# A change to a kernel

A Trainium2 kernel in raw Bass. Each change is traced through the code before it is run; then its result is given, and at the end why.

## The inputs

From the reference program:

~~~python
D_MODEL = 1024
BATCH = 1
SEQ = 512
DEPTH = 2
CHUNK = 64
N_MIXERS = 2
N_RWKV = (DEPTH + 1) // 2
N_MLSTM = DEPTH // 2
EPS = 1e-6
NEG = -1e30
RW_HEAD = 64
RW_HEADS = D_MODEL // RW_HEAD
LORA_W = 64
LORA_A = 64
LORA_G = 160
RW_SEGS = (D_MODEL, LORA_W, D_MODEL, D_MODEL, LORA_A, LORA_G)
RW_IN = sum(RW_SEGS)
GN_EPS = 64e-5
ML_HEADS = 8
ML_QK = D_MODEL // 2 // ML_HEADS
ML_V = D_MODEL // ML_HEADS
ML_QKW = 2 * ML_HEADS * ML_QK
ML_VW = ML_HEADS * ML_V
ML_IN = ML_QKW + 2 * ML_VW + 2 * ML_HEADS
CONV_W = 4
GATE_CAP = 15.0
D_FF = -(-(8 * D_MODEL) // (3 * 256)) * 256
N_RET_LAYERS = (DEPTH + 1) // 2
N_MLA_LAYERS = DEPTH // 2
ROPE_BASE = 10000.0
NORM_EPS = 1e-6
RET_HEADS = 4
RET_QK_DIM = D_MODEL // RET_HEADS
RET_V_DIM = 2 * RET_QK_DIM
RET_WIDTH = RET_HEADS * RET_V_DIM
RET_CHUNK = 128
MLA_HEADS = 16
MLA_NOPE = 128
MLA_ROPE = 64
MLA_V = 128
Q_LORA = 3 * D_MODEL // 4
KV_LORA = D_MODEL // 4
MLA_WIDTH = MLA_HEADS * MLA_V
Q_BLOCK = 128
PLE_DIM = 256
def setup_inputs(seed=0):
    out = dict(first_inputs(seed))
    for name, value in second_inputs(seed + 1).items():
        if name != "x":
            out[name + "_2"] = value
    return out
def setup_inputs(seed=0):
    import zlib
    import numpy as np
    out = dict(_drawn_inputs(seed))
    spreads = {}
    factors = {'rw_w2': 8.0,
     'rw_a0': 7.294,
     'rw_k_k': 6.302,
     'rw_k_a': 4.843,
     'rw_gn_w': 5.672,
     'rw_gn_b': 7.45,
     'ml_conv_b': 8.0,
     'ml_b_i': 23.401,
     'ml_hn_w': 4.421,
     'post_norm_g_2': 2.753,
     'ret_gn_g_2': 3.352,
     'mla_q_norm_g_2': 5.86,
     'mla_kv_norm_g_2': 3.603}
    for name, (base, spread) in spreads.items():
        noise = np.random.default_rng([zlib.crc32(name.encode()), seed]).standard_normal(out[name].shape)
        drawn = base * np.exp(spread * noise) if base else spread * noise
        out[name] = __import__('jax').numpy.asarray(drawn.astype(out[name].dtype))
    for name, factor in factors.items():
        out[name] = (out[name] * factor).astype(out[name].dtype)
    return out
~~~

## The kernel

This version passes the check below. Parts that the changes do not touch are left out, as marked.

~~~python
from contextlib import ExitStack
import numpy as np
import concourse.bass as bass
from concourse import mybir
F32 = mybir.dt.float32
F32R = mybir.dt.float32r
I32 = mybir.dt.int32
ALU = mybir.AluOpType
ACT = mybir.ActivationFunctionType
AX_X = mybir.AxisListType.X
P = 128
T = 512
D = 1024
KD = D // P
# ... lines 15 to 23 left out
ML_HEADS, ML_QK, ML_V, CONV_W, GATE_CAP = 8, 64, 128, 4, 15.0
# ... lines 25 to 41 left out
        self.sem, self.n = sem, 0
# ... lines 43 to 60 left out
class Chip:
    def __init__(self, nc, ctx, io):
# ... lines 63 to 77 left out
        self.ident = self.keep("ident", [P, P])
# ... lines 79 to 86 left out
        self.bank = [ctx.enter_context(nc.psum_tensor(f"bank{n}", [P, 512], F32)) for n in range(8)]
# ... lines 88 to 144 left out
    def keep_warm(self, pe, n, bank=7):
        for _ in range(n):
            pe.matmul(self.bank[bank][:, 0:P], self.ident[:, :], self.ones[:, :], start=True, stop=True)
# ... lines 148 to 157 left out
    def pe_features(self, pe, b0, u0, n, kt, rhs, before=None, split=None):
# ... lines 159 to 200 left out
    def pe_tokens(self, pe, b0, u0, n, kt, lhs, before=None, split=None, between=None):
# ... lines 202 to 236 left out
    def pe_long(self, pe, b0, u0, tiles, halves, kt, rhs, before=None, split=None):
# ... lines 238 to 273 left out
    def __init__(self, chip, b0, n, offset=None):
# ... lines 275 to 293 left out
    def wait(self, pe, b, i=0):
        pe.wait_ge(self.rest.sem, self.rest.of(self.place(b)) + 4 * i)
# ... lines 296 to 299 left out
    def __init__(self, chip, src, dst, tiles, gain, shift=None, bank=4, rstd=None, squares=None,
                 high=None, low=None, rooted=False):
# ... lines 302 to 305 left out
        self.gain, self.shift, self.bank = gain, shift, chip.bank[bank]
# ... lines 307 to 353 left out
        sem = self.scaled[0] if self.shift or self.high else self.normed[0]
# ... lines 355 to 372 left out
    def wait(self, eng, k):
        eng.wait_ge(self.normed[0], self.normed[1] + k + 1)
# ... lines 375 to 377 left out
    def __init__(self, chip, name, results, tally=None):
        tally = tally or chip.step_tally()
        self.name, self.sem, self.base = name, tally.sem, tally.take(results)
# ... lines 381 to 385 left out
        self.sem = tally.sem
# ... lines 387 to 391 left out
        chip.entries[chip.phase] = self
class Tail:
# ... lines 394 to 403 left out
        chip.tail = self
# ... lines 405 to 425 left out
    def tensor(self, pe):
# ... lines 427 to 438 left out
        for j in range(T // P):
            mm = pe.matmul(c.bank[5][:, tok(j)], self.cols[:, j:j + 1].to_broadcast([P, P]), c.ident[:, :],
# ... lines 441 to 473 left out
        chip.entries[chip.phase] = self
    def parts(self, k):
        return self.high(k), self.low(k)
    def wait(self, pe, k):
        pe.wait_ge(self.rest.sem, self.rest.of(k))
# ... lines 479 to 488 left out
        chip.tail = self
# ... lines 490 to 492 left out
        nxt, S = self.next(), len(self.scales)
# ... lines 494 to 501 left out
        nxt, S = self.next(), len(self.scales)
# ... lines 503 to 514 left out
        S = len(self.scales)
# ... lines 516 to 545 left out
CHUNK = 64
NC_ = T // CHUNK
SEGS = ("r", "k", "v", "w", "a", "g")
MIX_ROW = {"r": 0, "w": 1, "k": 2, "v": 3, "a": 4, "g": 5}
class Rwkv:
    def __init__(self, chip):
# ... lines 552 to 556 left out
        self.r, self.k, self.v, self.cum, self.nkk, self.kb = (self.all[:, n, :, :] for n in range(6))
        self.bsum = chip.keep("rw_bsum", [P, T])
        self.sgl = chip.keep("rw_sgl", [P, 2, T])
        chip.floor = chip.top
def head_group(n):
    return slice(32 * (n % 4), 32 * (n % 4) + 32)
def sum_heads(chip, pe, out, n, products, cols=slice(0, T)):
# ... lines 564 to 566 left out
def spread_heads(chip, pe, out, n, rows):
    g, col = head_group(n), 32 * (n % 4) + 2 * (n // 4)
    for h in range(2):
        mm = pe.matmul(out[h * HEAD:(h + 1) * HEAD, :], chip.ident[g, col + h:col + h + 1].to_broadcast([32, HEAD]),
                       rows[g, :], start=True, stop=True)
    return mm
def rwkv_project(chip):
    chip.limit = SBUF
# ... lines 575 to 588 left out
    raw = {"r": f.nkk, "k": f.kb, "w": f.nkk, "a": chip.x, "v": v_mix, "g": f.kb}
# ... lines 590 to 844 left out
    def vector(dve):
# ... lines 846 to 905 left out
        def key(n):
            dve.wait_ge(kk_spread.sem, kk_spread.of(n))
            dve.scalar_tensor_tensor(out=f.nkk[:, n, :], in0=f.k[:, n, :], scalar=chip.v("k_k")[:, n:n + 1],
# ... lines 909 to 923 left out
        for n in range(KD):
# ... lines 925 to 931 left out
            dve.scalar_tensor_tensor(out=f.kb[:, n, :], in0=f.nkk[:, n, :], scalar=-1.0, in1=f.kb[:, n, :],
# ... lines 933 to 964 left out
    def __init__(self, chip, name, per, pairs=KD):
        self.per = per
        self.step = Step(chip, "ch_" + name, per * pairs)
        self.sem = self.step.sem
    def wait(self, eng, p, k=None):
        eng.wait_ge(self.sem, self.step.of(p * self.per + (self.per - 1 if k is None else k)))
def rwkv_chunks(chip):
    f = chip.rwkv
    nc = chip.nc
    NS = 2 * (NC_ // 2)
    half_pairs = KD // 2
    low_top = chip.top
    chip.top = chip.x_offset
    SC = [chip.keep("scores_0", [P, 2, NC_, 3 * CHUNK])]
    BK = [chip.keep("keys", [P, NC_, 2 * CHUNK])]
    assert chip.top <= chip.x_offset + KD * T * 4
    chip.top = low_top
    SC.append(chip.keep("scores_1", [P, 2, NC_, 3 * CHUNK]))
    UV = [chip.keep(f"u_v_{n}", [P, NC_, 2, CHUNK]) for n in range(2)]
    slots = [chip.ring_offset + 4 * SLOT * n for n in range(SLOTS)]
    ada_slots = [chip.over("ada_slot", [P, 2, D], F32, slots[n]) for n in (1, 3)]
    W = chip.keep("w_rows", [P, NS, CHUNK])
    X1, Y1, Tm = (chip.keep(n, [P, NS, CHUNK]) for n in ("inv", "inv_t", "step_t"))
    ends = chip.keep("chunk_decay", [P, KD, NC_])
    assert chip.top <= SBUF - 8 * SLOT
    SC.append(chip.over("scores_2", [P, 2, NC_, 3 * CHUNK], F32, slots[2]))
    BK.append(chip.over("keys_1", [P, NC_, 2 * CHUNK], F32, slots[2]))
    UV.append(chip.over("u_v_2", [P, NC_, 2, CHUNK], F32, slots[2] + 24 * NC_ * CHUNK))
    e, en = chip.keep("decay", [P, NC_, CHUNK + 1]), chip.keep("growth", [P, NC_, CHUNK])
# ... lines 994 to 996 left out
    Lm = [Lm0, chip.over("level", [P, NS, CHUNK], F32, slots[0] + 8 * NC_ * CHUNK)]
# ... lines 998 to 1007 left out
    s_mm, masked = per("s_mm", 4), per("masked", 4)
# ... lines 1009 to 1015 left out
    inv_in = [per(f"inv_in_{n}", 32) for n in range(2)]
    zeros_out = Step(chip, "ch_zeros_out", 32)
    t1_mm, t1_out, t2_mm, t2_out = per("t1_mm", 1), per("t1_out", 1), per("t2_mm", 1), per("t2_out", 1)
    x1_mm, x1_out, y1_mm, y1_out = per("x1_mm", 1), per("x1_out", 1), per("y1_mm", 1), per("y1_out", 1)
    y2_mm, y2_out = per("y2_mm", 1), per("y2_out", 1)
    wu_mm, u_out, w_out = per("wu_mm", 2), per("u_out", 4), per("w_out", 2)
    no_mm, n_out, o_out = per("no_mm", 2), per("n_out", 1), per("o_out", 1)
    gr_mm, g_out, r_add = per("gr_mm", 2), per("g_out", 2), per("r_add", 2)
    US = 2 * (NC_ - 1)
    gs_mm, os_mm = per("state_mm", 1, US - 2), per("state_out_mm", 1, US)
    base, grew, state = per("state_base", 1, US - 2), per("state_grew", 1, US - 2), per("state", 1, US)
    os_out, summed, late = per("state_out", 1, US - 4), per("state_summed", 1, US - 2), per("state_late", 1, 4)
    f.sq_done = per("state_square", 1, NC_ - 1)
    b_g = chip.take_blocks(1)
    b_o = b_g + 1
    f.o_rounded, f.o_rest = Step(chip, "rw_o_rounded", 2), Step(chip, "rw_o_rest", 8)
    gate_mm, spread_mm, bonus = per("gate_mm", 1), per("bonus_spread", 1), per("bonus", 1)
    gate_out, biased, gated = per("gate_out", 1), per("bonus_biased", 1), per("bonus_gated", 1)
    ada_in, ada_sum = [per(f"ada_in_{s}", 16, KD + 1) for s in range(2)], per("ada_sum", 1, 2 * KD + 1)
    f.row_sums, f.last_merged = ada_sum, y1_out
    ada_biased, ada_one_plus = Step(chip, "ada_biased", 1), Step(chip, "ada_one_plus", 1)
    def rows(h):
        return slice(64 * h, 64 * h + 64)
    def row_slot(t):
        return ada_slots[t >= ROWS_EARLY][:, t % 2, :]
    def row_weights(t):
        if t < 2 * KD:
            return chip.io["first"][6 + t // 2, :, t % 2 * D:(t % 2 + 1) * D]
        return chip.io["gains"][0, 0, 0, :, t - 2 * KD, :]
    def row_column(t):
        return 3 * KD + t if t < 2 * KD else t
    def bank(n, w):
        return chip.bank[n][:, :].rearrange("p (q w) -> p q w", w=w)
    def systems(buf, p):
        return buf[:, p, :].rearrange("p (s n) -> p s n", n=CHUNK)
    def chunk(c):
        return slice(c * CHUNK, (c + 1) * CHUNK)
    def system(h, c):
        return 4 * h + c // 2
    def keys_of(p):
        return BK[1 if p == 1 else 0]
    def first_bank(p):
        return 0 if p == 1 else 4
    def rows_bank(p):
        return 7 if p == 1 else 5
    def outer_at(p):
        return {KD - 2: 4, KD - 1: 0}.get(p, 6)
    def new_at(p):
        return 6 if p == KD - 2 else 0
    def gains_at(p):
        return 6 if p == KD - 1 else 2
    def gate_at(n):
        return 6 if n and n % 2 == 0 else 4
    def square(ap):
        return ap[:, 0:256].rearrange("p (i j) -> p i j", j=16)
    def scores_of(p, par):
        return SC[p % 3][rows(par), :, par:NC_:2, :].rearrange("p h c n -> p (h c) n")
    ROWS_EARLY = 8
    ROWS_AT = (0, 0, 0, 1, 1, 1, 1, 2)
    LOADS_AT = (0, 0, 0, 1, 1, 0, 0, 0)
    def tensor(pe):
        def scores(p, part):
            for n in range(4):
                c = 4 * part + n
                for h in range(2):
                    mm = pe.matmul(chip.bank[first_bank(p) + 2 * part + h][:, n * P:(n + 1) * P]
                                   .rearrange("p (a t) -> p a t", a=2), keys_of(p)[rows(h), c, :], f.all[rows(h), 0:5:4, p, chunk(c)], start=True, stop=True)
                    if n == 3:
                        mm.then_inc(s_mm.sem, 1)
        def both(at_, mm_of, steps):
            for n in range(4):
                for h in range(2):
                    for par in range(2):
                        mm = mm_of(at_, par, h, 2 * n + par)
            mm.then_inc(steps.sem, 1)
        def to(bank_, par, h, c):
            return bank(bank_, CHUNK)[rows(par), system(h, c), :]
        def keys(p):
            for c in range(NC_):
                mm = pe.transpose(chip.bank[first_bank(p) + 2 + c // 4][:, (c % 4) * P:(c % 4 + 1) * P], keys_of(p)[:, c, :],
# ... lines 1096 to 1106 stand in the diff
            pe.matmul(values_out[0:64, 3 * P:], f.v[:, p, chunk(7)], chip.k("centring"), start=True, stop=True)
            pe.matmul(values_out[64:P, 3 * P:], f.v[:, p, chunk(0)], chip.k("centring"), start=True, stop=True)\
              .then_inc(av_mm.sem, 1)
        def outer(p, part):
            h = part
            for n in range(4):
                for par in range(2):
                    s = system(h, 2 * n + par)
                    mm = pe.matmul(chip.bank[outer_at(p) + part][rows(par), n * P:(n + 1) * P]
                                   .rearrange("p (a t) -> p a t", a=2),
                                   Y1[rows(par), s, :], f.all[rows(par), 1:4:2, p, chunk(s)], start=True, stop=True)
            mm.then_inc(wu_mm.sem, 1)
        def first_product(q):
            X = XY[q % 2]
            inv_in[0].wait(pe, q)
            level.wait(pe, q, 1)
            if 1 < q:
                g_out.wait(pe, min(q - 2, KD - 3))
                r_add.wait(pe, min(q - 2, KD - 3))
            both(2, lambda k, par, h, c: pe.matmul(
                to(k, par, h, c), Lm[q % 2][rows(par), system(h, c), :], X[rows(par), 0, system(h, c), :],
                start=True, stop=True), t1_mm)
        def rows_and_new_values(q):
            y2_out.wait(pe, q)
            bk_out.wait(pe, min(q + 2, KD - 1))
            if q >= KD - 2:
                a_out.wait(pe, KD - 1)
                r_out.wait(pe, KD - 1)
            outer(q, 0)
# ... lines 1136 to 1142 stand in the diff
            for n in range(2):
                for c in range(NC_):
                    for h in range(2):
                        keys_t, uv = SC[q % 3][:, h, c, 0:CHUNK], UV[q % 3][:, c, h, :]
                        reads = SC[q % 3][:, h, c, CHUNK:2 * CHUNK]
                        mm = pe.matmul(bank(new_at(q) + n, CHUNK)[rows(h), c, :], keys_t if n == 0 else uv,
# ... lines 1149 to 1154 stand in the diff
                for h in range(2):
                    for par in range(2):
                        c = 2 * n + par
                        mm = pe.matmul(chip.bank[gains_at(q) + par][rows(h), n * P:(n + 1) * P],
                                       W[rows(par), system(h, c), :], SC[q % 3][rows(par), h, c, 0:P],
                                       start=True, stop=True)
                        if n == 3 and h == 1:
                            mm.then_inc(gr_mm.sem, 1)
        w_gate = chip.ring[:, b_g % SLOTS, :].rearrange("p (j n) -> p j n", j=2)
        def gate_part(n, part):
            k = (slice(0, P), slice(0, LORA_G - P))[part]
            mm = pe.matmul(chip.bank[gate_at(n) + 1][:, :], w_gate[k, part, n * P:(n + 1) * P], f.sgl[k, part, :],
                           start=(part == 0), stop=(part == 1))
            if part:
                mm.then_inc(gate_mm.sem, 1)
        def bonus_spread(n):
            spread_heads(chip, pe, chip.bank[gate_at(n)][:, :], n, f.bsum).then_inc(spread_mm.sem, 1)
        def gate_tile(n):
            gate_part(n, 0)
            gate_part(n, 1)
            bonus_spread(n)
        def new_rows(n):
            v_out.wait(pe, n)
            both(rows_bank(n), lambda k, par, h, c: pe.matmul(
                to(k, par, h, c), SC[n % 3][rows(1 - par), h, c, 2 * CHUNK:3 * CHUNK],
                UV[n % 3][rows(1 - par), c, h, :], start=True, stop=True), r_mm)
        def all_scores(n):
            keyed.wait(pe, n)
            scores(n, 0)
            scores(n, 1)
# ... lines 1185 to 1191 stand in the diff
            inv_in[1].wait(pe, q)
            both(0, lambda k, par, h, c: pe.matmul(
                to(k, par, h, c), X[rows(par), 1, system(h, c), :], Tm[rows(par), system(h, c), :],
                start=True, stop=True), x1_mm)
            both(1, lambda k, par, h, c: pe.matmul(
                to(k, par, h, c), Tm[rows(par), system(h, c), :], X[rows(par), 1, system(h, c), :],
                start=True, stop=True), y1_mm)
        def second_x(q):
            x1_out.wait(pe, q)
            level.wait(pe, q, 3)
            both(0, lambda k, par, h, c: pe.matmul(
                to(k, par, h, c), systems(f.kb, q)[rows(par), system(h, c), :], X1[rows(par), system(h, c), :],
                start=True, stop=True), t2_mm)
        def second_y(q):
            t2_out.wait(pe, q)
            y1_out.wait(pe, q)
            both(1, lambda k, par, h, c: pe.matmul(
                to(k, par, h, c), Tm[rows(par), system(h, c), :], Y1[rows(par), system(h, c), :],
                start=True, stop=True), y2_mm)
        all_scores(0)
        all_scores(1)
        turned(0)
        turned(1)
        new_rows(0)
        bk_out.wait(pe, 0)
        new_rows(1)
        r_out.wait(pe, 1)
        all_scores(2)
        turned(2)
        bk_out.wait(pe, 1)
        first_product(0)
        a_out.wait(pe, 1)
        v_out.wait(pe, 1)
        x_and_y(0)
        second_x(0)
        second_y(0)
        new_rows(2)
        for p in range(2, KD):
            n, q, o = p + 1, p - 1, p - 2
            A = n < KD
            rows_and_new_values(o)
            if p > 2:
                first_product(q)
            results(o)
            gains_and_reads(o)
            if A:
                all_scores(n)
            if p == 2:
                g_out.wait(pe, o)
                r_add.wait(pe, o)
                first_product(q)
            n_out.wait(pe, o)
# ... lines 1244 to 1254 stand in the diff
        o, q = KD - 2, KD - 1
        rows_and_new_values(o)
        first_product(q)
        u_out.wait(pe, o)
        w_out.wait(pe, o)
        chip.wait_block(pe, b_g)
        gate_part(0, 0)
        x_and_y(q)
        gate_part(0, 1)
        second_x(q)
        bonus_spread(0)
        second_y(q)
        gains_and_reads(o)
        rows_and_new_values(q)
        results(o)
        results(q)
        n_out.wait(pe, o)
        o_out.wait(pe, o)
        gains_and_reads(q)
        gated.wait(pe, 0)
        gate_part(1, 0)
        gate_part(1, 1)
        g_out.wait(pe, o)
        r_add.wait(pe, o)
        n_out.wait(pe, q)
        o_out.wait(pe, q)
        for c in range(1, NC_):
            S = (X1, Y1)[(c - 1) % 2]
            for g in range(2):
                u = 2 * c + g
                state.wait(pe, u - 2)
                if u == 3:
                    g_out.wait(pe, KD - 1)
                if c < NC_ - 1:
                    for n in range(half_pairs):
                        for h in range(2):
                            p = half_pairs * g + n
                            mm = pe.matmul(bank(g, CHUNK)[rows(h), n, :], f.kb[rows(h), p, chunk(c)],
                                           S[rows(h), p, :], start=True, stop=True)
                    mm.then_inc(gs_mm.sem, 1)
                if u == 3:
                    r_add.wait(pe, KD - 1)
                if c == NC_ - 1:
                    late.wait(pe, g)
                elif c > 1:
                    os_out.wait(pe, u - 4)
                for n in range(half_pairs):
                    for h in range(2):
                        p = half_pairs * g + n
                        mm = pe.matmul(bank(2 + g, CHUNK)[rows(h), n, :], S[rows(h), p, :],
                                       f.r[rows(h), p, chunk(c)], start=True, stop=True)
                mm.then_inc(os_mm.sem, 1)
            if c == 1:
                bonus_spread(1)
            if c < NC_ - 1:
                if c > 1:
                    gated.wait(pe, c - 1)
                gate_tile(c + 1)
            if c == NC_ - 2:
                gated.wait(pe, 6)
                f.sq_done.wait(pe, 3)
                for n in range(6):
                    sum_heads(chip, pe, chip.bank[6], n, f.sq[:, n, 0:T // 2], slice(0, T // 2))
        pe.sem_inc(chip.gemm_done, 2)
    def scalar(act):
        act.wait_ge(first.sem, first.of(0))
        def grow(p):
            cum = systems(f.cum, p)
            if p:
                keyed.wait(act, p - 1)
                kept.wait(act, p - 1)
            act.activation(e[:, :, 1:CHUNK + 1], cum, ACT.Exp, scale=-KAPPA).then_inc(grown.sem, 1)
            act.activation(en[:, :, :], cum, ACT.Exp, scale=KAPPA).then_inc(grown.sem, 1)
            grown.wait(act, p, 0)
            act.activation(ends[:, p, :], e[:, :, CHUNK], ACT.Copy).then_inc(kept.sem, 1)
        def gate_copy(n):
            gate_mm.wait(act, n)
            wu_mm.wait(act, n)
            act.activation(f.cum[:, n, :], chip.bank[gate_at(n) + 1][:, :], ACT.Copy, scale=chip.v("gn_w")[:, n:n + 1])\
               .then_inc(gate_out.sem, 1)
        def gate_bias(n):
# ... lines 1336 to 1348 stand in the diff
            no_mm.wait(act, o, 1)
            act.activation(systems(f.nkk, o), bank(new_at(o) + 1, CHUNK), ACT.Copy).then_inc(o_out.sem, 1)
        def gains_out(o):
            for par in range(2):
                gr_mm.wait(act, o, par)
                act.activation(systems(f.kb, o)[:, par:NC_:2, :], bank(gains_at(o) + par, P)[:, :, 0:CHUNK], ACT.Copy)\
                   .then_inc(g_out.sem, 1)
        def keys_out(n):
            if n >= 3:
                gr_mm.wait(act, n - 3)
            for i in range(2):
                bk_mm.wait(act, n, i)
# ... lines 1361 to 1372 stand in the diff
            V, v_ = UV[n % 3], chip.bank[first_bank(n) + 1][:, :].rearrange("p (c h n) -> p c h n", h=2, n=CHUNK)
            act.activation(V[0:64, 1:NC_:2, :, :], v_[0:64, :, :, :], ACT.Copy).then_inc(v_out.sem, 1)
            act.activation(V[64:P, 2:NC_:2, :, :], v_[64:P, 0:3, :, :], ACT.Copy).then_inc(v_out.sem, 1)
            act.activation(V[64:P, 0, :, :], v_[64:P, 3, :, :], ACT.Copy).then_inc(v_out.sem, 1)
        def new_rows_out(n):
            r_mm.wait(act, n)
            act.activation(systems(f.k, n), bank(rows_bank(n), CHUNK), ACT.Copy).then_inc(r_out.sem, 1)
        def t1_out_of(q):
            t1_mm.wait(act, q)
            if q:
                y2_mm.wait(act, q - 1)
            act.activation(Tm[:, :, :], bank(2, CHUNK), ACT.Copy).then_inc(t1_out.sem, 1)
        def t2_out_of(q):
            t2_mm.wait(act, q)
            act.activation(Tm[:, :, :], bank(0, CHUNK), ACT.Copy).then_inc(t2_out.sem, 1)
        def flip(p):
            solved.wait(act, p)
            if p >= 2:
                inv_out[0][0].wait(act, p - 2)
                inv_out[0][1].wait(act, p - 2)
            act.activation(square(sub[:, p % 2, 0, :]), square(sub[:, p % 2, 1, :]).rearrange("p m j -> p j m"), ACT.Copy)\
               .then_inc(flipped.sem, 1)
# ... lines 1395 to 1410 stand in the diff
        new_rows_out(2)
# ... lines 1412 to 1421 stand in the diff
            gains_out(o)
            if p == 2:
                t1_out_of(q)
            if A:
                if n + 1 < KD:
# ... lines 1427 to 1450 stand in the diff
        gains_out(q)
        gate_copy(1)
        def o_high(s):
            chip.wait_block(act, b_o + s)
            act.activation(chip.w_high[:, (b_o + s) % 2, :], chip.ring[:, (b_o + s) % SLOTS, :], ACT.Copy)\
               .then_inc(f.o_rounded.sem, 1)
        o_high(0)
        for c in range(1, NC_):
            for g in range(2):
                u = 2 * c + g
                if c < NC_ - 2:
                    os_mm.wait(act, u - 2)
                    act.activation(f.r[:, half_pairs * g:half_pairs * (g + 1), chunk(c)],
                                   bank(2 + g, CHUNK)[:, 0:half_pairs, :], ACT.Copy).then_inc(os_out.sem, 1)
            if c < NC_ - 1:
                summed.wait(act, 2 * c - 1)
            else:
                late.wait(act, 1)
            act.activation(f.sq[:, :, chunk(c - 1)], f.r[:, :, chunk(c - 1)], ACT.Square).then_inc(f.sq_done.sem, 1)
            if c == 5:
                act.activation(f.table[:, :], chip.gn_eps[:, :], ACT.Sqrt)
            if c == 1:
                gate_bias(1)
            if c < NC_ - 1:
                gate_copy(c + 1)
                gate_bias(c + 1)
            if c == 2:
                o_high(1)
    def vector(dve):
        dve.memset(e[:, :, 0:1], 1.0).then_inc(first.sem, 1)
        dve.memset(XY[0][:, :, :, :], 0.0).then_inc(cleared.sem, 1)
        dve.memset(sub[:, :, :, :], 0.0).then_inc(cleared.sem, 1)
        dve.wait_ge(cleared.sem, cleared.of(1))
        dve.memset(sub[:, :, 1, 0:256:17], 1.0).then_inc(diagonal.sem, 1)
        dve.wait_ge(first.sem, first.of(0))
        def key(p):
            grown.wait(dve, p)
            a, r = systems(f.nkk, p), systems(f.r, p)
            dve.tensor_tensor(a, a, e[:, :, 0:CHUNK], ALU.mult).then_inc(keyed.sem, 1)
            dve.tensor_tensor(r, r, e[:, :, 1:CHUNK + 1], ALU.mult).then_inc(keyed.sem, 1)
            if p >= 2:
                bk_mm.wait(dve, p - 1 if p > 2 else 0)
            two = keys_of(p)[:, :, :].rearrange("p (c a) n -> p c (a n)", a=2).rearrange("p c (a n) -> p c a n", n=CHUNK)
            pairs_of = lambda ap: ap.rearrange("p (c a) n -> p c a n", a=2)
            dve.tensor_tensor(two[:, :, 0:4:3, :], pairs_of(systems(f.kb, p)), pairs_of(en[:, :, :]), ALU.mult)\
               .then_inc(keyed.sem, 1)
            dve.tensor_tensor(two[:, :, 1:3, :], pairs_of(systems(f.k, p)), pairs_of(en[:, :, :]), ALU.mult)\
               .then_inc(keyed.sem, 1)
        def blocks(ap):
            return ap.rearrange("p (b x) -> p b x", b=2)[:, :, 0:128].rearrange("p b (i j) -> p b i j", j=16)[:, :, 0:8, 0:8]
        low_blocks, low_all = blocks(low_t), square(low_t)
        product8 = prod_[:, 0:128].rearrange("p (b i j) -> p b i j", b=2, i=8)
        product = prod_[:, :].rearrange("p (i j k) -> p i j k", i=8, j=8)
        def solve_blocks(p):
            y_blocks = blocks(sub[:, p % 2, 1, :])
            rows_in.wait(dve, p)
            if p >= 2:
                inv_out[1][0].wait(dve, p - 2)
                inv_out[1][1].wait(dve, p - 2)
                flipped.wait(dve, p - 2)
            elif p == 0:
                dve.wait_ge(diagonal.sem, diagonal.of(0))
            for j in range(1, 8):
                k = 2 * (j - 1)
                if j > 1:
                    solved.wait(dve, p, k - 1)
                dve.tensor_tensor(product8[:, :, 0:j, 0:j], y_blocks[:, :, 0:j, 0:j],
                                  low_blocks[:, :, 0:j, j].unsqueeze(2).to_broadcast([64, 2, j, j]), ALU.mult)\
                   .then_inc(solved.sem, 1)
                solved.wait(dve, p, k)
                dve.tensor_reduce(y_blocks[:, :, 0:j, j], product8[:, :, 0:j, 0:j], AX_X, ALU.add)\
                   .then_inc(solved.sem, 1)
        def start_corner(p):
            y_all = square(sub[:, p % 2, 1, :])
            solved.wait(dve, p, 13)
            dve.tensor_tensor(product, low_all[:, 0:8, 8:16].unsqueeze(2).to_broadcast([64, 8, 8, 8]),
                              y_all[:, 8:16, 8:16].rearrange("p k j -> p j k").unsqueeze(1)
                              .to_broadcast([64, 8, 8, 8]), ALU.mult).then_inc(solved.sem, 1)
            solved.wait(dve, p, 14)
            dve.tensor_reduce(half[:, :, :], product, AX_X, ALU.add).then_inc(solved.sem, 1)
# ... lines 1531 to 1550 left out
        def mask(n, only=None):
# ... lines 1552 to 1556 left out
            for part in range(2) if only is None else (only,):
                for h in range(2):
                    s_mm.wait(dve, n, 2 * part + h)
                    dve.tensor_tensor(SC[n % 3][:, h, 4 * part:4 * part + 4, CHUNK:3 * CHUNK],
                                      bank(first_bank(n) + 2 * part + h, P),
                                      chip.k("causal").unsqueeze(1).to_broadcast([P, 4, P]), ALU.mult)\
                       .then_inc(masked.sem, 1)
# ... lines 1564 to 1571 left out
        def add_reads(o):
            for par in range(2):
                g_out.wait(dve, o, par)
                r = systems(f.r, o)[:, par:NC_:2, :]
# ... lines 1576 to 1580 left out
        def merge_y(q):
            if q:
                wu_mm.wait(dve, q - 1)
# ... lines 1584 to 1610 left out
        for p in range(3, KD):
            n, q, o = p + 1, p - 1, p - 2
            A = n < KD
            last_merge(o)
            if A:
# ... lines 1616 to 1619 left out
            if A:
# ... lines 1621 to 1645 left out
        def collect_late(c):
            for g in range(2):
                os_mm.wait(dve, 2 * c + g - 2)
                dve.tensor_tensor(f.r[:, half_pairs * g:half_pairs * (g + 1), chunk(c)],
                                  bank(2 + g, CHUNK)[:, 0:half_pairs, :],
                                  f.nkk[:, half_pairs * g:half_pairs * (g + 1), chunk(c)], ALU.add)\
# ... lines 1652 to 1654 left out
        wu_mm.wait(dve, KD - 1)
# ... lines 1656 to 1659 left out
        for c in range(1, NC_ - 1):
# ... lines 1661 to 1683 left out
        collect_late(NC_ - 2)
        ada_sum.wait(dve, 2 * KD - 1)
        ada_finish(chip, dve, 3 * KD, 5 * KD, ada_biased, ada_one_plus)
        collect_late(NC_ - 1)
    def gpsimd(pool):
        for p in range(KD):
            masked.wait(pool, p)
            if p == 1:
                masked.wait(pool, 2, 0)
# ... lines 1693 to 1706 left out
        for g in range(2):
            pool.tensor_copy(f.r[:, half_pairs * g:half_pairs * (g + 1), chunk(0)],
                             f.nkk[:, half_pairs * g:half_pairs * (g + 1), chunk(0)]).then_inc(summed.sem, 1)
        y2_mm.wait(pool, KD - 1)
        for c in range(1, NC_ - 1):
# ... lines 1712 to 1719 left out
    def collect(pool, u):
# ... lines 1721 to 1723 left out
        pool.tensor_tensor(r, r, f.nkk[:, half_pairs * g:half_pairs * (g + 1), chunk(c)], ALU.add)\
            .then_inc(summed.sem, 1)
    def sync(sp, phase):
# ... lines 1727 to 1739 left out
        def send_lower(p):
            masked.wait(sp, p)
# ... lines 1742 to 1817 left out
    chip.limit = SBUF - 8 * SLOT
    f = chip.rwkv
    rows = chip.keep("gn_rows", [P, T])
# ... lines 1821 to 1934 left out
    chip.floor = chip.base_floor
# ... lines 1936 to 2052 left out
        w_high, w_low, bank = self.high_place(d, i), self.place(d, i, 1), self.bank(d, name)
# ... lines 2054 to 2193 left out
    rows = [(chip.io["gains"][layer, 1, n // 4][:, n % 4, :], m + 40 + n) for n in range(KD)]
# ... lines 2195 to 2508 left out
def mlstm(chip):
# ... lines 2510 to 2512 left out
    W = ML_V + 1
# ... lines 2514 to 2517 left out
    v = chip.keep("v_tok", [P, ST, H, W])
# ... lines 2519 to 2529 left out
    nd = chip.keep("num_den", [P, ST, W])
    squares = chip.keep("num_squares", [P, ST, P])
    cols = chip.keep("token_cols", [P, 7, ST, 1])
    rows = chip.keep("gate_rows", [40, 5, T])
# ... lines 2534 to 2539 left out
    rows = range(ADA_EARLY, 40)
# ... lines 2541 to 2580 left out
    def tensor(pe):
# ... lines 2582 to 2585 left out
        def gate_columns():
            pe.wait_ge(gate_v.sem, gate_v.of(4))
            for n in range(ST):
                mm = pe.matmul(chip.bank[7][:, n * H:(n + 1) * H], ee[:, n * P:(n + 1) * P], chip.ident[0:H, 0:H],
                               start=True, stop=True)
            mm.then_inc(cols_mm.sem, 1)
            for n in range(ST):
                mm = pe.matmul(chip.bank[6][:, n * H:(n + 1) * H], mt[:, n * P:(n + 1) * P], chip.ident[0:H, 0:H],
                               start=True, stop=True)
            mm.then_inc(cols_mm.sem, 1)
        def broadcast(hd):
            if hd >= 2:
                pe.wait_ge(bc_ready.sem, bc_ready.of(hd - 2))
            pe.matmul(chip.bank[4 + hd % 2][:, :], chip.ident[0:H, hd:hd + 1].to_broadcast([H, P]), mm_,
# ... lines 2600 to 2616 left out
        def sums(hd):
# ... lines 2618 to 2623 left out
            for j in range(ST):
                out = last_bank(hd)[:, 0:W] if j == ST - 1 else chip.bank[7][:, j * W:(j + 1) * W]
# ... lines 2626 to 2629 left out
        def turn(hd):
# ... lines 2631 to 2633 left out
            for j in range(ST):
                mm = pe.transpose(turned_bank(hd)[:, j * P:(j + 1) * P], nd[:, j, 0:P], chip.ident[:, :])
# ... lines 2636 to 2705 left out
    def scalar(act):
# ... lines 2707 to 2762 left out
        def copy_sums(hd):
# ... lines 2764 to 2766 left out
            act.activation(nd[:, 0:ST - 1, :], chip.bank[7][:, 0:(ST - 1) * W].rearrange("p (a n) -> p a n", a=ST - 1),
                           ACT.Copy).then_inc(nd_copy.sem, 1)
            act.activation(nd[:, ST - 1, :], last_bank(hd)[:, 0:W], ACT.Copy).then_inc(nd_copy.sem, 1)
# ... lines 2770 to 2806 left out
    def vector(dve):
# ... lines 2808 to 2815 left out
        dve.memset(v[:, :, :, ML_V:W], 1.0).then_inc(padded.sem, 1)
# ... lines 2817 to 2862 left out
        def normalise(hd):
            d = nd[:, :, ML_V:W]
# ... lines 2865 to 2976 left out
    def __init__(self, chip, column, tables_first=False):
        self.chip, self.column = chip, column
# ... lines 2979 to 3020 left out
    def wait(self, eng):
        eng.wait_ge(self.ready.sem, self.ready.of(0))
# ... lines 3023 to 3025 left out
        chip.post, self.chip, self.phase = self, chip, chip.phase
    def next(self):
        return self.chip.entries[self.phase + 1]
def retention(chip):
# ... lines 3030 to 3055 left out
    before = chip.tail
# ... lines 3057 to 3062 left out
    both, roots, inverse = Step(chip, "ret_both", 1), Step(chip, "ret_in_root", 2), Step(chip, "ret_inverse", 2)
# ... lines 3064 to 3084 left out
    def tensor(pe):
# ... lines 3086 to 3109 left out
        def outs(hd):
            pe.wait_ge(wt_rest.sem, wt_rest.of(hd * ST + ST - 1))
            for j in range(VT):
                pe.wait_ge(v_rest.sem, v_rest.of(8 * hd + 4 * (j // 2) + 3))
                for i in range(ST):
                    out = chip.bank[4 + j][:, i * P:T]
                    pe.matmul(out, v_high[:, i, tok(j)], weight_high[:, later(i)], start=(i == 0), stop=False)
                    pe.matmul(out, v_high[:, i, tok(j)], weight_low[:, later(i)], start=False, stop=False)
                    mm = pe.matmul(out, v_low[:, i, tok(j)], weight_high[:, later(i)], start=False, stop=(i == ST - 1))
                mm.then_inc(o_mm.sem, 1)
# ... lines 3120 to 3124 left out
        def spread_rstd(hd):
            pe.wait_ge(recip.sem, recip.of(hd))
            for t in range(ST):
                mm = pe.matmul(chip.bank[1][:, tok(t)], rstd_col[:, t:t + 1].to_broadcast([P, P]), chip.ident[:, :],
# ... lines 3129 to 3134 left out
        for i in range(ST):
            mm = pe.matmul(chip.bank[6][:, i:i + 1], rho[:, tok(i)], chip.ident[:, 0:1],
# ... lines 3137 to 3140 left out
        for hd, (b, u) in enumerate(heads):
# ... lines 3142 to 3151 left out
            outs(hd)
# ... lines 3153 to 3405 left out
        chip.entries[chip.phase] = self
        split.prefetched = split.swapped = True
    def tensor(self, pe):
        chip = self.c
# ... lines 3410 to 3429 left out
        chip, a = self.c, self.a
# ... lines 3431 to 3496 left out
    def wait(self, pe, k):
        pe.wait_ge(self.rest.sem, self.rest.of(k))
# ... lines 3499 to 3505 left out
    chip.top = chip.base_floor + 4 * 6 * KD * T
# ... lines 3507 to 3516 left out
        tail, chip.out_ready = None, added
# ... lines 3518 to 3554 left out
def mla(chip):
# ... lines 3556 to 3582 left out
    chip.top = chip.base_floor + 7 * 4 * KD * T
# ... lines 3584 to 3593 left out
    before = chip.tail
# ... lines 3595 to 3618 left out
    masked, top = (Step(chip, "mla_" + n, H * ST) for n in ("masked", "max"))
# ... lines 3620 to 3634 left out
    def tensor(pe):
# ... lines 3636 to 3639 left out
        chip.pe_features(pe, b_r, u_r, 1, KD, h_parts, split=split)
        chip.pe_features(pe, b_g, u_g, 4, KD, h_parts, split=split)
# ... lines 3642 to 3646 left out
        for qt in range(4):
# ... lines 3648 to 3683 left out
            def values(hd):
                for i in range(ST):
# ... lines 3686 to 3688 left out
                    for j in range(i, ST):
                        if i == 0:
                            pe.wait_ge(soft.sem, soft.of(hd * ST + j))
                        mm = pe.transpose(chip.bank[i % 2][:, tok(j)], pr[:, row(j, i, i + 1)], chip.ident[:, :])
# ... lines 3693 to 3821 left out
    def vector(dve):
# ... lines 3823 to 3871 left out
        for qt in range(4):
# ... lines 3873 to 3917 left out
            def maxima(hd):
                for j in range(ST):
# ... lines 3920 to 3924 left out
                    dve.tensor_tensor(s[:, j * P:w], s[:, j * P:w], chip.k("later"), ALU.add)\
                       .then_inc(masked.sem, 1)
                    dve.wait_ge(masked.sem, masked.of(n))
# ... lines 3928 to 3969 left out
def block_trunk(nc, io, phases):
    with ExitStack() as ctx:
        chip = Chip(nc, ctx, io)
# ... lines 3973 to 4028 left out
        def _(pool):
            pool.memset(chip.ident[:, :], 0.0).then_inc(const_ready, 1)
            pool.wait_ge(const_ready, CONSTS - 1)
            pool.affine_select(out=chip.ident[:, :], in_=chip.ident[:, :], compare_op=ALU.not_equal, fill=1.0,
# ... lines 4033 to 4071 left out
    both = weight_blocks(w[:, :2 * P], KD, P), weight_blocks(w[:, FF:FF + 2 * P], KD, P)
# ... lines 4073 to 4195 left out
~~~

## The check

Each version is built for the chip and then run in the instruction-level simulator with its race detector on. The run must end, and the outputs must be finite and agree with the reference within bounds. A version can fail by a data race, a semaphore race, a deadlock, NaN or inf, wrong values, a read of memory that it has not written, or a refusal by the build. The simulator fills memory that was never written with NaN and refuses most reads of bytes that still belong to an earlier tile.

## Change 1, to the kernel above

~~~diff
--- before.py
+++ after.py
@@ -1096,11 +1096,13 @@
                                   chip.ident[:, :])
                 if c % 4 == 3:
                     mm.then_inc(bk_mm.sem, 1)
-        def rows_and_values(p):
-            rows_out_, values_out = chip.bank[first_bank(p)], chip.bank[first_bank(p) + 1]
+        def turned_rows(p):
             for n in range(4):
-                mm = pe.transpose(rows_out_[:, n * P:(n + 1) * P], f.nkk[:, p, n * P:(n + 1) * P], chip.ident[:, :])
+                mm = pe.transpose(chip.bank[first_bank(p)][:, n * P:(n + 1) * P], f.nkk[:, p, n * P:(n + 1) * P],
+                                  chip.ident[:, :])
             mm.then_inc(av_mm.sem, 1)
+        def centred_values(p):
+            values_out = chip.bank[first_bank(p) + 1]
             for n in range(3):
                 pe.matmul(values_out[:, n * P:(n + 1) * P], f.v[:, p, CHUNK + n * P:CHUNK + (n + 1) * P],
                           chip.k("centring"), start=True, stop=True)
@@ -1136,7 +1138,8 @@
             outer(q, 1)
         def results(q):
             u_out.wait(pe, q)
-            w_out.wait(pe, q)
+            if q == KD - 1:
+                w_out.wait(pe, q)
             bk_out.wait(pe, q)
             r_out.wait(pe, min(q + 2, KD - 1))
             t2_out.wait(pe, q)
@@ -1149,6 +1152,7 @@
                                        uv if n == 0 else reads, start=True, stop=True)
                 mm.then_inc(no_mm.sem, 1)
         def gains_and_reads(q):
+            w_out.wait(pe, q)
             if 1 <= q < KD - 2:
                 t1_out.wait(pe, q + 1)
             for n in range(4):
@@ -1185,7 +1189,8 @@
         def turned(n):
             masked.wait(pe, n)
             keys(n)
-            rows_and_values(n)
+            turned_rows(n)
+            centred_values(n)
         def x_and_y(q):
             X = XY[q % 2]
             t1_out.wait(pe, q)
@@ -1244,11 +1249,15 @@
             o_out.wait(pe, o)
             x_and_y(q)
             if A:
-                masked.wait(pe, n)
+                masked.wait(pe, n, 0)
+                turned_rows(n)
+            if A:
+                masked.wait(pe, n, 3)
                 keys(n)
             second_x(q)
             if A:
-                rows_and_values(n)
+                masked.wait(pe, n, 1)
+                centred_values(n)
             second_y(q)
             if A:
                 new_rows(n)
@@ -1336,13 +1345,17 @@
             bonus.wait(act, n)
             act.activation(f.v[:, n, :], f.v[:, n, :], ACT.Identity, bias=chip.v("gn_b")[:, n:n + 1])\
                .then_inc(biased.sem, 1)
-        def new_values_out(o, h):
-            wu_mm.wait(act, o, h)
-            outs = chip.bank[outer_at(o) + h][:, :].rearrange("p (c a n) -> p c a n", a=2, n=CHUNK)
-            for par in range(2):
-                act.activation(UV[o % 3][rows(par), par:NC_:2, h, :], outs[rows(par), :, 0, :], ACT.Copy)\
-                   .then_inc(u_out.sem, 1)
-            act.activation(W[:, 4 * h:4 * h + 4, :], outs[:, :, 1, :], ACT.Copy).then_inc(w_out.sem, 1)
+        def outs(o, h):
+            return chip.bank[outer_at(o) + h][:, :].rearrange("p (c a n) -> p c a n", a=2, n=CHUNK)
+        def new_values_out(o):
+            for h in range(2):
+                wu_mm.wait(act, o, h)
+                for par in range(2):
+                    act.activation(UV[o % 3][rows(par), par:NC_:2, h, :], outs(o, h)[rows(par), :, 0, :], ACT.Copy)\
+                       .then_inc(u_out.sem, 1)
+        def w_rows_out(o):
+            for h in range(2):
+                act.activation(W[:, 4 * h:4 * h + 4, :], outs(o, h)[:, :, 1, :], ACT.Copy).then_inc(w_out.sem, 1)
         def results_out(o):
             no_mm.wait(act, o, 0)
             act.activation(systems(f.k, o), bank(new_at(o), CHUNK), ACT.Copy).then_inc(n_out.sem, 1)
@@ -1361,12 +1374,13 @@
                 act.activation(SC[n % 3][:, :, 4 * i:4 * i + 4, 0:CHUNK].rearrange("p h c n -> p c h n"),
                                chip.bank[first_bank(n) + 2 + i][:, :].rearrange("p (c h n) -> p c h n", h=2, n=CHUNK), ACT.Copy)\
                    .then_inc(bk_out.sem, 1)
-        def rows_and_values_out(n):
+        def rows_out_of(n):
             av_mm.wait(act, n, 0)
             grown.wait(act, n)
             act.activation(systems(f.cum, n).rearrange("p (h c) n -> p c h n", h=2),
                            chip.bank[first_bank(n)][:, :].rearrange("p (c h n) -> p c h n", h=2, n=CHUNK), ACT.Copy)\
                .then_inc(a_out.sem, 1)
+        def values_out_of(n):
             av_mm.wait(act, n, 1)
             if n >= 3:
                 no_mm.wait(act, n - 3)
@@ -1395,16 +1409,19 @@
         grow(0)
         grow(1)
         keys_out(0)
-        rows_and_values_out(0)
+        rows_out_of(0)
+        values_out_of(0)
         grow(2)
         keys_out(1)
-        rows_and_values_out(1)
+        rows_out_of(1)
+        values_out_of(1)
         new_rows_out(0)
         new_rows_out(1)
         flip(0)
         grow(3)
         keys_out(2)
-        rows_and_values_out(2)
+        rows_out_of(2)
+        values_out_of(2)
         t1_out_of(0)
         flip(1)
         t2_out_of(0)
@@ -1412,10 +1429,10 @@
         for p in range(2, KD):
             n, q, o = p + 1, p - 1, p - 2
             A = n < KD
+            new_values_out(o)
             if o:
                 gr_mm.wait(act, o - 1)
-            new_values_out(o, 0)
-            new_values_out(o, 1)
+            w_rows_out(o)
             if p > 2:
                 t1_out_of(q)
             results_out(o)
@@ -1427,24 +1444,25 @@
                     grow(n + 1)
                 if p > 2:
                     flip(p)
+                rows_out_of(n)
                 keys_out(n)
             if p in (2, KD - 1):
                 flip(p)
             t2_out_of(q)
             if A:
-                rows_and_values_out(n)
+                values_out_of(n)
                 new_rows_out(n)
         o, q = KD - 2, KD - 1
+        new_values_out(o)
+        t1_out_of(q)
         gr_mm.wait(act, o - 1)
-        new_values_out(o, 0)
-        t1_out_of(q)
-        new_values_out(o, 1)
+        w_rows_out(o)
         gate_copy(0)
         t2_out_of(q)
         gate_bias(0)
+        new_values_out(q)
         gr_mm.wait(act, o)
-        new_values_out(q, 0)
-        new_values_out(q, 1)
+        w_rows_out(q)
         results_out(o)
         gains_out(o)
         results_out(q)
~~~

### Trace

1. Hunks in order.
 - PE `rows_and_values` splits into `turned_rows` (bank `first_bank(p)`, `av_mm` 0) and `centred_values` (bank `first_bank(p)+1`, `av_mm` 1).
 - `results` keeps its `w_out` wait only for q = 7, and `gains_and_reads` gains one.
 - `turned` calls both halves.
 - The PE loop runs `turned_rows` after `masked` 0, `keys` after `masked` 3 and `centred_values` after `masked` 1.
 - ACT `new_values_out` splits into a UV part (`u_out`) and `w_rows_out` (W, `w_out`).
 - ACT `rows_and_values_out` splits into `rows_out_of` (`a_out`) and `values_out_of` (`v_out`).
 - The ACT prologue calls both in the old order.
 - The ACT loop puts the UV copies before the `gr_mm` wait, and `rows_out_of` before `keys_out`.
 - The tail reorders the same calls for o = 6 and q = 7.

2. Does `masked.wait(pe, n, 0)` cover bank 4? The loop calls the pieces for n = 3..7, where `first_bank(n)` is 4. Scores with part and h use bank `4 + 2*part + h`, and `mask` increments once per part and h in that same order. So index 0 is the read of bank 4, 1 is bank 5, 2 is bank 6 and 3 is bank 7. `wait` tests `k is None`, so 0 is a real index: the target is `step.of(4n)`. Rows write bank 4 after index 0, keys write banks 6 and 7 after index 3, and values write bank 5 after a wait already implied by index 3. While DVE still reads banks 5 to 7, PE writes only bank 4. The Trainium skill's PSUM page makes a collision a matter of bank and quadrant, so separate banks are clear.

3. Are the inputs of `turned_rows` ready earlier? It transposes `f.nkk[:, n]`. `all_scores(n)` on the same PE queue waits `keyed` in full, and `key` writes `nkk` first. ACT's `results_out(o)` writes `f.nkk` at o = n-3, a different plane. The identity and output shape are unchanged, so the operands remain legal.

4. `av_mm` order: in each n, rows increment first and values second, and n rises. `rows_out_of` waits index 0 and `values_out_of` waits index 1. The numbering agrees with the old one.

5. Is `f.cum` overwritten too early by `rows_out_of(n)`? It keeps `grown.wait(act, n)`, both increments, so both Exp reads of `cum` at n are complete. At n = 3, `grow(3)` stands in the prologue; at n = 4, `grow(4)` stands in the p = 2 trip. The next printed reader is `outer(n)`, which is ordered in step 7.

6. Does a moved `a_out` take away an order on `bk_out`? In the loop `a_out(n)` no longer implies `bk_out(n)`. PE names `bk_out` itself: `rows_and_new_values(q)` waits `min(q + 2, KD - 1)`. Thus before `outer(1)` writes banks 6 and 7, `bk_out(3)` has been met, and before `outer(6)`, `bk_out(7)`. Unseen DVE or sync lines may name these steps; their contents are not guessed.

7. Does `outer` have its rows? At q = 0 the prologue waits `a_out(1)` and `r_out(1)`. At q = 1, `results(0)` waited `r_out(2)`, and ACT issues `new_rows_out(2)` after `rows_out_of(2)`. At q = 4, `results(3)` waited `r_out(5)`, later on the ACT queue than `a_out(5)`; ACT is strict FIFO. At 6 and 7, `a_out(7)` and `r_out(7)` are waited explicitly. The same `r_out(n-1)` frees banks 4 and 5 before `all_scores(n)`.

8. The UV copies now precede `gr_mm.wait(act, o - 1)`. Can they overwrite UV slots still being read? UV is a ring of three, so the old reader is `results(o-3)`. ACT already waited on it in `values_out_of(o)`: `no_mm.wait(act, n - 3)`. For o = 3 that is `no_mm(0)`, for o = 7 `no_mm(4)`; o = 0..2 have no earlier user. `new_rows(o)` also reads UV, but rows `1-par` for chunk parity par, while the copies write rows par; `r_out(o)` was waited anyway. The `gr_mm` wait protects W, and W is still written after it.

9. With `results` no longer waiting `w_out` for q < 7, which banks remain in use? For q = 0..5, outer uses 6 and 7, results 0 and 1. `w_rows_out` may be reading 6 and 7 while PE writes 0 and 1. For q = 6, outer uses 4 and 5, results 6 and 7. For q = 7 both use 0 and 1, and there the wait stays: `if q == KD - 1`.

10. Is W read before it is complete? `gains_and_reads(q)` begins with `w_out.wait(pe, q)` for both halves. In the loop it precedes `all_scores(n)`, which overwrites banks 6 and 7, so the W halves of those banks have been copied. At p = 7 the same wait for o = 5 comes before `results(6)` uses 6 and 7. The tail's explicit `u_out(6)` and `w_out(6)` waits precede gate writes to bank 5 and bonus writes to bank 4.

11. Bank 0 before an earlier `results(o)`: `rows_and_new_values(o)` waits `y2_out(o)`, and `results` keeps `t2_out(o)`; `second_x(o)` waited `x1_out(o)`. Those reads stay covered without the removed wait. Banks 2 and 3 before gains still have `first_product(q)`'s `g_out` and `r_add` of o-1, and `t1_out(o+1)`.

12. Deadlock, middle trip p = 4 (o = 2, q = 3, n = 5). ACT waits in turn `wu_mm(2)`, `gr_mm(1)`, `t1_mm(3)`, `no_mm(2)`, `gr_mm(2)`, `av_mm(5,0)`, `bk_mm(5)`, `t2_mm(3)`, `av_mm(5,1)`, `r_mm(5)`. PE issues outer, first product, results, gains, scores, x and y, rows, keys, second x, values, second y, new rows: the same order. PE's `w_out(2)` needs only `gr_mm(1)` from the prior trip. At p = 2, `t1_out_of(1)` follows `gains_out(0)` on ACT; PE's `first_product(1)` waits `g_out(0)`, already issued. No cycle.

13. Tail. ACT waits `wu_mm(6)`, `t1_mm(7)`, `y2_mm(6)`, `gr_mm(5)`, then gate 0, `t2_mm(7)`, the bias, `wu_mm(7)`, `gr_mm(6)`. PE issues `outer(6)` both halves, `first_product(7)`, then waits `w_out(6)`; `gr_mm(5)` belongs to p = 7. Later PE issues `gains_and_reads(6)` and `outer(7)`, then `results(6)`; `results(7)` waits `w_out(7)`, which needs `gr_mm(6)`, already issued. No cycle here either.

14. Names: `outs(o, h)` replaces a local with the same view, and no printed call to the removed functions remains. The copies use the same partition slices and fp32, so no new operand form appears.

15. Weighing: every moved access has a printed wait. The riskiest is the UV copy ahead of `gr_mm`, closed by `no_mm.wait(act, n - 3)`; next is results without `w_out`, closed by disjoint banks and the q = 7 exception. Residual doubt is an unseen DVE or sync wait that relied on `a_out` following `bk_out`. The forecast is a pass.

Verdict before the run: it passes the check (chance of passing: 90 in 100).

### Result

The version passed the check. It also gave the right result on a Trainium2 chip.

## Why change 1 passed

A near version failed with a data race:

~~~text
PsumBankConflict: PSUM bank conflict (core 0): PE WRITE(bank0) and the earlier Activation READ(bank0) both use PSUM bank 0, partitions 0-31, and nothing orders them: the earlier instruction is Activation instruction #335 and engine PE is only synchronized with Activation instructions through #334.
Prior Instruction I-16763 : ACT Activation wait:S[step43]>=14 out=[dt.float32@w_rows_44_92_set:[[512, 128], [1, 256]]] in=[dt.float32@bank0_set+64:[[512, 128], [128, 4], [1, 64]], 0, 1, 0] func=ActivationFunctionType.Copy  update:S[step39]++1
[cut]
~~~

From that version to this one:

~~~diff
--- before.py
+++ after.py
@@ -1139,4 +1139,6 @@
         def results(q):
             u_out.wait(pe, q)
+            if q == KD - 1:
+                w_out.wait(pe, q)
             bk_out.wait(pe, q)
             r_out.wait(pe, min(q + 2, KD - 1))
~~~

The weak place is the last pair. `outer_at` gives `KD - 1: 0` and `new_at(7)` returns 0, so outer and results share banks 0 and 1. ACT's `w_rows_out(q)` may still be reading them when PE reaches `results(q)`, which overwrites them. The lines that keep this right are `if q == KD - 1:` and `w_out.wait(pe, q)`. For q = 0..5 outer uses banks 6 and 7 and results 0 and 1; for q = 6 it is 4 and 5 against 6 and 7.

The near version lacks just those lines. Its message names an ACT Copy from `bank0_set+64` into `w_rows`, the first half of `w_rows_out(7)`. Its wait for 14 fits `gr_mm.wait(act, o)` at o = 6: seven pairs of two increments. PE is synchronized through #334, likely the last `u_out` copy, and the copy read is #335. The message does not name the PE instruction; it is likely the first results matmul of q = 7.

The rule, from the message and the Trainium skill's PSUM page: two engines may not be in one bank and quadrant unless something orders them. The near version on a chip: not run.

The trace in hindsight. Step 9 decided it: it worked out the banks for each q and closed the clash at 7 with `if q == KD - 1`. One step is loose. Step 12 says "PE's `w_out(2)` needs only `gr_mm(1)`"; the W copies also follow `wu_mm.wait(act, o, h)` for o = 2 in `new_values_out`. PE issues `outer(2)` before that wait, so it adds no cycle. Its list of ACT waits also leaves out `y2_mm(2)` in `t1_out_of(3)` and the waits in `grow(6)` and `flip(4)`, so the part of the deadlock check that runs through DVE was not traced. Step 15 ranked the UV copy as riskiest; the near version broke in the place it put next.

Steps 6 and 15 left open whether an unseen DVE or sync wait had relied on `a_out` following `bk_out`; the simulator pass found no such fault in this build. Step 2 rested on the printed part of `mask`.

To carry over. When a wait on a bank's reader is dropped because producer and consumer normally use different banks, evaluate the bank functions for every pair, the last ones above all, and keep the wait where they coincide.
